# A change to a kernel

A Trainium2 kernel in raw Bass for eight cores. Each change is traced through the code before it is run; then its result is given, and at the end why.

## The inputs

From the reference program:

~~~python
D_MODEL = 2048
BATCH = 1
SEQ = 256
DEPTH = 1
MEM_LEN = 256
EPS = 1e-6
SGU_HEADS = 8
SGU_DIM = 128
SGU_CHUNK = 128
SGU_WIDTH = SGU_HEADS * SGU_DIM
DIFF_HEADS = 8
DIFF_QK_DIM = 64
DIFF_V_DIM = 128
DIFF_WIDTH = DIFF_HEADS * DIFF_V_DIM
DIFF_QK_WIDTH = DIFF_HEADS * 2 * DIFF_QK_DIM
Q_BLOCK = 128
MIX_WIDTH = SGU_WIDTH + DIFF_WIDTH
IN_WIDTH = 2 * SGU_WIDTH + 2 * DIFF_QK_WIDTH + DIFF_WIDTH
REL_BUCKETS = 32
REL_MAX_DIST = 128
CROSS_HEADS = 4
CROSS_HEAD_DIM = D_MODEL // CROSS_HEADS
PEER_HEADS = 8
PEER_NKEYS = 128
PEER_N_EXPERTS = PEER_NKEYS * PEER_NKEYS
PEER_QDIM = 256
PEER_HALF = PEER_QDIM // 2
PEER_TOPK = 16
PEER_CHUNK = 128
kernel_name = "hybrid_sgu_diffattn_peer_layer"
~~~

The reference program's inputs, by name, type and shape, before any split over the cores:

~~~text
x: float32 [1, 256, 2048]
mem: float32 [1, 256, 2048]
norm_mix_g: float32 [1, 2048]
w_in: float32 [1, 2048, 5120]
sgu_norm_g: float32 [1, 8, 128]
sgu_w: float32 [1, 8, 128, 128]
sgu_b: float32 [1, 8, 128]
q_norm_g: float32 [1, 64]
k_norm_g: float32 [1, 64]
lambda_q1: float32 [1, 64]
lambda_k1: float32 [1, 64]
lambda_q2: float32 [1, 64]
lambda_k2: float32 [1, 64]
diff_subln_g: float32 [1, 128]
rel_bias: float32 [32, 8]
w_out: float32 [1, 2048, 2048]
norm_cross_g: float32 [1, 2048]
norm_mem_g: float32 [1, 2048]
w_cq: float32 [1, 2048, 2048]
w_ckv: float32 [1, 2048, 4096]
cq_norm_g: float32 [1, 512]
ck_norm_g: float32 [1, 512]
w_co: float32 [1, 2048, 2048]
norm_ffn_g: float32 [1, 2048]
peer_wq: float32 [1, 2048, 2048]
peer_keys: float32 [1, 8, 2, 128, 128]
peer_u: float32 [1, 16384, 2048]
peer_v: float32 [1, 16384, 2048]
~~~

## The kernel

This version passes the check below. Parts that the changes do not touch are left out, as marked.

~~~python
from contextlib import ExitStack
import concourse.bass as bass
from concourse import mybir
ALU = mybir.AluOpType
ACT = mybir.ActivationFunctionType
AX = mybir.AxisListType
F32 = mybir.dt.float32
F32R = mybir.dt.float32r
U32 = mybir.dt.uint32
P = 128
CORES = 8
D = 2048
KC = D // P
TOK = 256
OWN = TOK // CORES
NB = 512
PAIR = 2
UNITS = KC // PAIR
EPS = 1e-6
DIFF_H, DIFF_D, DIFF_V = 8, 64, 128
SGU_H, SGU_D = 8, 128
CROSS_H, CROSS_D = 4, 512
PH, NK, TOPK = 8, 128, 16
LAM_INIT = 0.2
NEG = -1.0e30
LOW = -3.0e38
SPAN = 160
BUCKETS = 32
RAW = 22
NH = 3
LEAD = NH - 1
SLOTS = 11
ULEAD = 6
ULEAD_LAST = 2
EARLY = 8
ROUNDS = 2
AFTER = 34
PICKS = ROUNDS * TOPK
SEGMENTS = ("k0 k0", "k1 q0 q1 k1 q0 q1", "v0 v1 v0 v1", "u0 u1 u0 u1", "d0 d1 c0 d0 c0 d1",
            "o0 c1 o1 o0 c1 o1", "o2 c2 o3 o2 c2 o3", "c3 x0 x0 c3 x1 x1",
            *(f"{b} {b}" for b in ("x2", "x3", "y0", "y1", "y2", "y3", "w0", "w1", "w2", "w3", "p0", "p1", "pause", "p2", "p3")))
STEPS, _next = [], {}
for _b in " ".join(SEGMENTS).split():
    for _ in range(4):
        _r = _next.get(_b, 0)
        _next[_b] = _r + 1
        STEPS.append(None if _b == "pause" else (_b, _r))
SCHEDULE = [unit for unit in STEPS if unit]
AT = {unit: g for g, unit in enumerate(SCHEDULE)}
END = {unit[0]: g for g, unit in enumerate(STEPS) if unit and unit[1] == UNITS - 1}
K0_LATE = 9
ORDER = sorted(END, key=lambda b: END[b] + K0_LATE * (b == "k0"))
NUM = {name: n for n, name in enumerate(ORDER)}
OWN_BLOCKS = [b for b in ORDER if b[0] in "qudoxywp"]
TURN = {name: n for n, name in enumerate(OWN_BLOCKS)}
SOURCE = {"u": ("w_in", 0), "v": ("w_in", 2), "q": ("w_in", 4), "k": ("w_in", 6), "d": ("w_in", 8),
          "c": ("w_ckv", 0), "y": ("w_ckv", 4), "o": ("w_out", 0), "x": ("w_cq", 0), "w": ("w_co", 0), "p": ("peer_wq", 0)}
BANK, BEFORE = {}, {}
_last = {}
for _b in ORDER:
    BANK[_b] = 5 if _b == "k0" else 0 if _b[0] in "kc" else 2 + sum(o[0] not in "kc" for o in BANK) % 2
    BEFORE[_b] = _last.get(BANK[_b])
    _last[BANK[_b]] = _b
WIDE = 2
STREAM = [(b, r) for b, r in SCHEDULE if r % WIDE == 0]
PLACE = {(b, r + j): WIDE * i + j for i, (b, r) in enumerate(STREAM) for j in range(WIDE)}
SPLIT = "kcv"
SPLITS = []
for _b, _r in SCHEDULE:
    if _b in ("k0", "c0"):
        SPLITS.append(("x" if _b == "k0" else "m", _b, _r))
    if _b[0] in SPLIT:
        SPLITS.append(("w", _b, _r))
NTH_SPLIT = {key: n for n, key in enumerate(SPLITS)}
SPLIT_UNITS = [(b, r) for kind, b, r in SPLITS if kind == "w"]
NTH_UNIT = {unit: n for n, unit in enumerate(SPLIT_UNITS)}
BY_STEP, _n = [], 0
for _unit in SCHEDULE:
    _n += _unit[0][0] in SPLIT
    BY_STEP.append(_n)
G_MIX, G_MEM, G_CROSS, G_FFN = 0, 16, 32, 48
CQG, CKG, QG, KG, SUBG, SGG, MASK, SGB, WS, LAMB = 64, 68, 72, 73, 74, 75, 83, 115, 371, 627
SMALL = 883
class Steps:
    def __init__(self, eng, sem):
        self.eng, self.sem, self.n = eng, sem, 0
    def done(self, ins):
        ins.then_inc(self.sem, 1)
        self.n += 1
        return self.n
    def settle(self):
        self.eng.wait_ge(self.sem, self.n)
    def run(self, ins):
        self.done(ins)
        self.settle()
def hybrid_layer(nc, x_rows, x_own, mem, small, onehot, rel_bias, w_in, w_ckv, w_out, w_cq, w_co, peer_wq,
# ... lines 97 to 99 left out
    with ctx:
        def sb(name, shape, dt=F32):
            return ctx.enter_context(nc.sbuf_tensor(name, shape, dt))
        def sem(name):
            return ctx.enter_context(nc.semaphore(name))
        with nc.sbuf_tensor("hn_hi", [P, KC, TOK], F32R) as hn_hi, nc.sbuf_tensor("hn_lo", [P, KC, TOK], F32R) as hn_lo:
            pass
        place = sb("place", [P, 2 * KC * TOK])
        second = sb("second", [P, 6144])
        kd = second[:, 0:2048].rearrange("p (m c) -> p m c", m=2)
        v = second[:, 2048:3072]
        qz = second[:, 3072:4096].rearrange("p (h c) -> p h c", c=P)
        kT = second[:, 4096:6144].rearrange("p (h k) -> p h k", k=TOK)
        squares, v_squares = second[:, 4096:6144], second[:, 0:1024]
        x_squares = squares.rearrange("p (k c) -> p k c", c=P)
        mem_squares = second[:, 0:2048].rearrange("p (k c) -> p k c", c=P)
        k_m = second[:, 0:2048].rearrange("p (b m c) -> p b m c", b=2, m=2)
        kT_m = second[:, 2048:6144].rearrange("p (k m) -> p k m", m=TOK)
        seen = second[:, 2048:6144].rearrange("p (k n) -> p k n", n=DIFF_H * OWN)
        with nc.sbuf_tensor("w_lo", [P, RAW, PAIR * NB], F32R) as w_lo:
            pass
        raw = sb("raw", [P, RAW, PAIR * NB])
        with nc.sbuf_tensor("w_hi", [P, NH, PAIR * NB], F32R) as w_hi:
# ... lines 123 to 127 left out
        keysT = natural[:, D:2 * D].rearrange("p (a k) -> p a k", k=NK)
        spare = [t % (RAW // WIDE) for t in range(len(STREAM) - RAW // WIDE, len(STREAM) - 8)]
        slots = [a[:, n * D:(n + 1) * D] for a, which in ((place, range(4)), (second, (1, 2)), (third, (0,))) for n in which]
        slots += [raw[:, WIDE * n:WIDE * (n + 1)].rearrange("p s c -> p (s c)") for n in spare]
# ... lines 132 to 134 left out
        bias = sb("bias", [P, 4, 2, P])
        logit = sb("logit", [P, 4, TOK])
        aT = sb("aT", [P, 2, DIFF_H, OWN])
        h, hg, stat = (sb(n, [P, KC, OWN]) for n in ("h", "hg", "stat"))
# ... lines 139 to 172 left out
        chosen = pick[:, 704:736]
        cand = logit[:].rearrange("p a b -> p (a b)")[:, 0:256]
        cand_left = logit[:].rearrange("p a b -> p (a b)")[:, 256:512]
        same = logit[:].rearrange("p a b -> p (a b)")[:, 512:768].rearrange("p (k a) -> p k a", a=TOPK)
        index_f, index = sb("index_f", [P, PICKS]), sb("index", [P, PICKS], U32)
        gate, act_u, gsum = sb("gate", [P, PICKS]), sb("act_u", [P, PICKS]), sb("gsum", [P, 4])
        picked = sb("picked", [P, 4, OWN])
        res = y[:, 0]
        ps = [ctx.enter_context(nc.psum_tensor(f"ps{i}", [P, NB], F32)) for i in range(8)]
        raw_in = [sem(f"raw_in{s}") for s in range(RAW // WIDE)]
        hi_done, lo_done, used, evac = sem("hi_done"), sem("lo_done"), sem("used"), sem("evac")
        turned, turn_read = sem("turned"), sem("turn_read")
        gain_in = sem("gain_in")
        small_in, own_in, keys_in = sem("small_in"), sem("own_in"), sem("keys_in")
        x_in, early_in = [sem(f"x_in{j}") for j in range(5)], [sem(f"early_in{j}") for j in range(WIDE)]
        mem_in = [sem(f"mem_in{j}") for j in range(2)]
        x_turned, mem_turned = sem("x_turned"), sem("mem_turned")
        consts, sels, ident_in = sem("consts"), sem("sels"), sem("ident_in")
        dve_step, act_step, pool_step = sem("dve_step"), sem("act_step"), sem("pool_step")
        own_sums, own_mean = sem("own_sums"), sem("own_mean")
        x_norm, own_root = sem("x_norm"), sem("own_root")
        mem_norm = sem("mem_norm")
        own_gained = sem("own_gained")
        hot_in, toep_ps, toep_sb, toep_out, bias_in = sem("hot_in"), sem("toep_ps"), sem("toep_sb"), sem("toep_out"), sem("bias_in")
        lam_sum, lam_exp = sem("lam_sum"), sem("lam_exp")
        k_squared, k_ready, k_turned, k_out = sem("k_squared"), sem("k_ready"), sem("k_turned"), sem("k_out")
        q_squared, q_mean, q_ready = sem("q_squared"), sem("q_mean"), sem("q_ready")
        v_squared, v_ready, gating_ps = sem("v_squared"), sem("v_ready"), sem("gating_ps")
        u_scaled, u_gelu, gated = sem("u_scaled"), sem("u_gelu"), sem("gated")
        score_ps, logit_max, probs, weights, aT_ps, aT_out = (sem(n) for n in ("score_ps", "logit_max", "probs", "weights", "aT_ps", "aT_out"))
        seen_ps, seen_out_a, seen_out_d, d_turned = sem("seen_ps"), sem("seen_out_a"), sem("seen_out_d"), sem("d_turned")
        o_squared, o_mean, o_ready = sem("o_squared"), sem("o_mean"), sem("o_ready")
        c_sums, c_ready, c_turned, c_out_a, c_out_d = (sem(n) for n in ("c_sums", "c_ready", "c_turned", "c_out_a", "c_out_d"))
        h_added, h_gained, h_sums, h_mean, h_norm = (
            [sem(f"{n}{i}") for i in (1, 2)] for n in ("h_added", "h_gained", "h_sums", "h_mean", "h_norm"))
        xq_squared, xq_mean, xq_ready, x_score, x_max, x_exp, x_prob, x_pT, x_pT_out, x_ctx, x_ctx_g = (
            sem(n) for n in ("xq_squared", "xq_mean", "xq_ready", "x_score", "x_max", "x_exp", "x_prob", "x_pT", "x_pT_out",
                             "x_ctx", "x_ctx_g"))
        x_root, k_sum, k_root, q_root, v_sum, v_root, mem_root, o_root, c_root, xq_root = (
            sem(n) for n in ("x_root", "k_sum", "k_root", "q_root", "v_sum", "v_root", "mem_root", "o_root", "c_root", "xq_root"))
        h_root = [sem(f"h_root{i}") for i in (1, 2)]
        att_sum = sem("att_sum")
        copied, x4_ps, x4_out = sem("copied"), sem("x4_ps"), sem("x4_out")
        pq_ready, sub_ps, sub_out, indexed, gate_in, gate_exp = (sem(n) for n in ("pq_ready", "sub_ps", "sub_out", "indexed", "gate_in", "gate_exp"))
        rows_in = [sem(f"rows_in{s}") for s in range(SLOTS)]
        dotted, gelued, spread_out, summed, finished = (sem(n) for n in ("dotted", "gelued", "spread_out", "summed", "finished"))
        bank_summed = sem("bank_summed")
        res_out = sem("res_out")
        toep_rows = nc.dram_tensor("toep_rows", [DIFF_H, 2 * SPAN], F32, kind="Internal").ap()
        def each_unit(stream, end, side):
            for g, unit in enumerate(STEPS + [None] * AFTER):
                if unit:
                    stream(*unit)
                for name in ORDER:
                    if 0 <= g - END[name] - 1 < AFTER:
                        side(name, g - END[name] - 1)
                if unit and unit[1] == UNITS - 1:
                    end(unit[0])
        LAST_HN = max(AT[b, UNITS - 1] for b in ORDER if b[0] in "kv")
        MEM_FROM = AT["d1", 3]
        HN_UNITS = BY_STEP[LAST_HN]
        def split_ahead(name, r):
            g = AT[name, r]
            n = min(BY_STEP[g] + LEAD, HN_UNITS if g < MEM_FROM else len(SPLIT_UNITS))
            return NTH_SPLIT[("w", *SPLIT_UNITS[n - 1])]
        gathers, n_u = [], 0
        for n in range(PICKS):
            lead = max(ULEAD_LAST, ULEAD - n // 6)
            while n_u < min(n + lead, PICKS):
                gathers.append(("u", n_u))
                n_u += 1
            gathers.append(("v", n))
        DOTS = {("p1", 10 + 2 * n): n for n in range(EARLY - 1)} | {("p3", 3): EARLY - 1}
        GELUS = {(b, r + 1): n for (b, r), n in DOTS.items()}
        turn_of = {g: i for i, g in enumerate(gathers)}
        def landed(eng, b, r):
            i = PLACE[b, r] // WIDE
            if i == 0:
                eng.wait_ge(early_in[r], 16)
                return
            eng.wait_ge(raw_in[i % (RAW // WIDE)], 16 * (i // (RAW // WIDE) + (i % (RAW // WIDE) > 0)))
        def seen_bank(n):
            return ps[(5, 6, 0, 1)[n % 4]]
        def turned_bank(kind, r):
            return ps[r % 4 if kind == "x" else 5 + r % 2]
        block = ctx.enter_context(nc.Block())
        @block.sync
        def _(sp):
            sp.dma_start(smalls[:, 0:KC], small[:, 0:KC]).then_inc(gain_in, 16)
            for i, (b, r) in enumerate(STREAM):
                if i >= RAW // WIDE:
                    b0, r0 = STREAM[i - RAW // WIDE]
                    sp.wait_ge(used, AT[b0, r0 + WIDE - 1] + 1)
                name, first = SOURCE[b[0]]
                at = PLACE[b, r] % RAW
                if i == 0:
                    for j in range(WIDE):
                        sp.dma_start(natural[:, 512 * j:512 * (j + 1)], x_rows[0][:, 512 * j:512 * (j + 1)]).then_inc(x_in[j], 16)
                        sp.dma_start(raw[:, at + j], sources[name][first * UNITS // WIDE][:, j]).then_inc(early_in[j], 16)
                    continue
                if b == "k0":
                    j = r // WIDE
                    sp.dma_start(natural[:, 1024 * j:1024 * (j + 1)], x_rows[j]).then_inc(x_in[j + 1], 16)
                sp.dma_start(raw[:, at:at + WIDE], sources[name][((first + int(b[1])) * UNITS + r) // WIDE]).then_inc(raw_in[i % (RAW // WIDE)], 16)
                if (b, r) == ("k0", 2):
                    sp.dma_start(smalls[:, KC:], small[:, KC:]).then_inc(small_in, 16)
                if (b, r) == ("k0", 4):
                    sp.dma_start(h[:], x_own).then_inc(own_in, 16)
                if (b, r) == ("w0", 6):
                    sp.wait_ge(x_ctx, CROSS_H)
                    sp.dma_start(keysT, keys).then_inc(keys_in, 16)
            sp.wait_ge(res_out, 1)
            sp.dma_start(out, res).then_inc(finished, 16)
            sp.wait_ge(finished, 16)
        @block.gpsimd
        def _(pool):
            g = Steps(pool, pool_step)
            g.run(pool.memset(relb[:], NEG))
            pool.dma_start(relb[0:BUCKETS], rel_bias).then_inc(hot_in, 16)
            pool.dma_start(hot, onehot).then_inc(hot_in, 16)
            g.run(pool.memset(ident[:], 0.0))
            pool.affine_select(out=ident[:], in_=ident[:], compare_op=ALU.not_equal, fill=1.0, base=0,
                               pattern=[[-1, P]], channel_multiplier=1).then_inc(ident_in, 1)
            for a, value in ((ones_d, 1.0 / D), (ones_v, 1.0 / DIFF_V), (ones_c, 1.0 / CROSS_D), (ones_h, 0.0), (eps, EPS)):
                g.run(pool.memset(a[:], value))
            for c in range(2):
                rows = slice(64 * c, 64 * c + 64)
                g.run(pool.memset(ones_h[rows, rows], 1.0 / DIFF_D))
            g.run(pool.iota(iota[:], pattern=[[1, TOPK]], base=0, channel_multiplier=0, allow_small_or_imprecise_dtypes=True))
            g.run(pool.memset(coef_c, 1.0))
            pool.memset(qz.rearrange("p h c -> p (h c)"), 0.0).then_inc(consts, 1)
            pool.wait_ge(own_in, 16)
            g.run(pool.tensor_tensor(sqo[:], h[:], h[:], ALU.mult))
            g.run(pool.tensor_tensor(sqo[:, 0:8], sqo[:, 0:8], sqo[:, 8:16], ALU.add))
            g.run(pool.tensor_tensor(sqo[:, 0:4], sqo[:, 0:4], sqo[:, 4:8], ALU.add))
            g.run(pool.tensor_tensor(sqo[:, 0:2], sqo[:, 0:2], sqo[:, 2:4], ALU.add))
            pool.tensor_tensor(sqo[:, 0], sqo[:, 0], sqo[:, 1], ALU.add).then_inc(own_sums, 1)
            pool.wait_ge(toep_sb, 1)
            pool.dma_start(toep_rows, toep).then_inc(toep_out, 16)
            pool.wait_ge(toep_out, 16)
            for a in range(4):
                for s in range(2):
                    pool.dma_start(bias[OWN * a:OWN * (a + 1), :, s],
                                   bass.AP(tensor=toep_rows.tensor, offset=(a // 2) * 2 * SPAN + s * SPAN,
                                           ap=[[1, OWN], [4 * SPAN, 4], [1, P]])).then_inc(bias_in, 16)
            pool.wait_ge(evac, NUM["k1"] + 1)
            pool.wait_ge(x_root, 1)
            for m in range(2):
                pool.tensor_tensor(squares[:, m * 1024:(m + 1) * 1024], kd[:, m], kd[:, m], ALU.mult).then_inc(k_squared, 1)
            pool.wait_ge(evac, NUM["v1"] + 1)
            pool.wait_ge(k_turned, 2)
            pool.tensor_tensor(v_squares, v, v, ALU.mult).then_inc(v_squared, 1)
            for j in range(2):
                pool.wait_ge(seen_ps, 4 * (j + 1))
                pool.dma_start(natural[:, D * j:D * (j + 1)], mem[j]).then_inc(mem_in[j], 16)
            def squares_of(n, cleared):
                for b in range(4):
                    c = slice(4 * b, 4 * b + 4)
                    pool.wait_ge(h_added[n], b + 1)
                    if b == 0:
                        pool.wait_ge(*cleared)
                    g.run(pool.tensor_tensor(sqo[:, c], h[:, c], h[:, c], ALU.mult))
                    if b:
                        g.run(pool.tensor_tensor(sqo[:, 0:4], sqo[:, 0:4], sqo[:, c], ALU.add))
                g.run(pool.tensor_tensor(sqo[:, 0:2], sqo[:, 0:2], sqo[:, 2:4], ALU.add))
                pool.tensor_tensor(sqo[:, 0], sqo[:, 0], sqo[:, 1], ALU.add).then_inc(h_sums[n], 1)
            squares_of(0, (own_mean, 1))
            squares_of(1, (h_mean[0], 1))
            pool.wait_ge(used, AT["p1", UNITS - 1] + 1)
            for i, (kind, n) in enumerate(gathers):
                pool.wait_ge(indexed, n // TOPK + 1)
                if i == SLOTS - 1:
                    pool.wait_ge(x4_out, 4)
                if i >= SLOTS:
                    before, m = gathers[i - SLOTS]
                    pool.wait_ge(dotted if before == "u" else summed, m + 1)
                pool.indirect_dma_start(out=slots[i % SLOTS], out_offset=None, in_=peer_u if kind == "u" else peer_v,
                                        in_offset=bass.IndirectOffsetOnAxis(ap=index[:, n:n + 1], axis=0)).then_inc(rows_in[i % SLOTS], 16)
        @block.scalar
        def _(act):
            st = Steps(act, act_step)
            nxt = [0]
            def hi_up_to(last):
                while nxt[0] <= last:
                    kind, b, r = SPLITS[nxt[0]]
                    if kind == "w":
                        landed(act, b, r)
                        n = NTH_UNIT[b, r]
                        if n >= NH:
                            act.wait_ge(used, AT[SPLIT_UNITS[n - NH]] + 1)
                        act.activation(w_hi[:, n % NH], raw[:, PLACE[b, r] % RAW], ACT.Copy).then_inc(hi_done, 1)
                    else:
                        if nxt[0] == 0:
                            act.wait_ge(gain_in, 16)
                        if kind == "m" and r == 0:
                            act.wait_ge(used, LAST_HN + 1)
                        act.wait_ge(x_turned if kind == "x" else mem_turned, r + 1)
                        gain = G_MIX if kind == "x" else G_MEM
                        for c in range(PAIR):
                            k = PAIR * r + c
                            ins = act.activation(hn_hi[:, k], turned_bank(kind, r)[:, c * TOK:(c + 1) * TOK], ACT.Copy, scale=smalls[:, gain + k:gain + k + 1])
                        ins.then_inc(hi_done, 1)
                    nxt[0] += 1
            def stream(name, r):
                hi_up_to(split_ahead(name, r))
                if name == "q0" and r in (1, 2):
                    for j in range(5):
                        act.wait_ge(x_in[j], 16)
                    st.run(act.activation(x_squares, rows_of[:, :, r - 1], ACT.Square, accum_out=ssx[:, r - 1:r]))
                if name == "q0" and r == 3:
                    act.wait_ge(consts, 1)
                    root(rsx[:], ssx, 1.0 / D).then_inc(x_root, 1)
                if name == "c0" and r in (2, 3):
                    m = r - 2
                    if m == 0:
                        act.wait_ge(v_sum, 1)
                        act.wait_ge(k_turned, 4)
                        act.wait_ge(mem_in[0], 16)
                        act.wait_ge(mem_in[1], 16)
                    st.run(act.activation(mem_squares, rows_of[:, :, m], ACT.Square, accum_out=mss[:, m:m + 1]))
                if name == "c0" and r == 4:
                    root(rsm[:], mss, 1.0 / D).then_inc(mem_root, 1)
            def copy_out(name):
                kind, b = name[0], int(name[1])
                bank = BANK[name]
                act.wait_ge(used, AT[name, UNITS - 1] + 1)
                if name in TURN:
                    if TURN[name] >= 2:
                        act.wait_ge(turned, TURN[name] - 1)
                    cols = P if kind == "d" else NB
                    act.activation(y[:, TURN[name] % 2, 0:cols], ps[bank][:, 0:cols], ACT.Copy).then_inc(evac, 1)
                elif kind == "v":
                    act.activation(v[:, b * NB:(b + 1) * NB], ps[bank][:], ACT.Gelu, scale=rsx[:, 0:1]).then_inc(evac, 1)
                else:
                    if name == "c0":
                        act.wait_ge(mem_norm, 1)
                    for m in range(2):
                        to, rs = (k_m[:, b % 2, m], rsm) if kind == "c" else (kd[:, m, b * NB:(b + 1) * NB], rsx)
                        ins = act.activation(to, ps[bank + m][:], ACT.Copy, scale=rs[:, m:m + 1])
                    ins.then_inc(evac, 1)
            def end(name):
                if name != "k0":
                    copy_out(name)
            def side(name, r):
                kind, b = name[0], int(name[1])
                if name == "k0":
# ... lines 419 to 424 left out
                    if r == 2:
                        act.wait_ge(toep_ps, 1)
                        act.activation(toep, ps[4][0:DIFF_H, 0:2 * SPAN], ACT.Copy).then_inc(toep_sb, 1)
                if name == "k1" and r in (12, 14):
                    m = (r - 12) // 2
                    for a in range(2):
                        act.wait_ge(k_turned, 2 * m + a + 1)
                        act.activation(kT[:, 4 * a:4 * a + 4, m * P:(m + 1) * P], ps[5 + a][:].rearrange("p (h k) -> p h k", h=4),
                                       ACT.Copy).then_inc(k_out, 1)
                if name == "k1" and r == 6:
                    act.wait_ge(k_sum, 2)
# ... lines 436 to 449 left out
                if name == "q1" and r == 23:
                    act.wait_ge(aT_ps, 1)
                    for kt in range(2):
                        ins = act.activation(aT[:, kt].rearrange("p h t -> p (h t)"), ps[5][:, kt * TOK:(kt + 1) * TOK], ACT.Copy, scale=rsx[:, kt:kt + 1])
                    ins.then_inc(aT_out, 1)
                if name == "q1" and r in (24, 26, 28, 30):
                    act.wait_ge(seen_ps, r - 24 + 1)
                    for c in range(PAIR):
                        k = PAIR * (r - 24) + c
                        ins = act.activation(seen[:, k], seen_bank(r - 24)[:, c * TOK:(c + 1) * TOK], ACT.Copy, scale=smalls[:, G_MIX + k:G_MIX + k + 1])
                    ins.then_inc(seen_out_a, 1)
                if name == "u1":
# ... lines 462 to 474 left out
                if kind == "c" and r == 6:
                    act.wait_ge(c_turned, 2 * b + 1)
                    act.activation(kT_m[:, 4 * b:4 * b + 2].rearrange("p a m -> p (a m)"), ps[5][:], ACT.Copy).then_inc(c_out_a, 1)
                if name in ("o3", "w3") and r == 7:
                    i = 0 if kind == "o" else 1
                    act.wait_ge(h_mean[i], 1)
                    root(rso[:, 1 + i], ps[7][:, 96:96 + OWN]).then_inc(h_root[i], 1)
                if kind == "x" and r == 6:
                    act.wait_ge(xq_mean, b + 1)
                    root(rq[:, 0:OWN], ps[7][:, 64:64 + OWN]).then_inc(xq_root, 1)
                if kind == "x":
                    if r == 8:
                        act.wait_ge(x_max, b + 1)
                        act.activation(cp, ps[6][0:OWN, 0:TOK], ACT.Exp, bias=cst[:, 0:1], accum_out=cst[:, 1:2]).then_inc(x_exp, 1)
                    if r == 11:
                        act.wait_ge(x_pT, b + 1)
                        if b == 2:
                            act.wait_ge(x_ctx, 2)
                        for m in range(2):
                            ins = act.activation(pT[:, m, b % 2 * OWN:(b % 2 + 1) * OWN], ps[7][:, m * OWN:(m + 1) * OWN], ACT.Copy, scale=rsm[:, m:m + 1])
                        ins.then_inc(x_pT_out, 1)
                if name == "p1" and r in (5, 6, 7, 8):
                    n = r - 5
                    act.wait_ge(x4_ps, n + 1)
                    act.activation(x4[:, n * NB:(n + 1) * NB], ps[n % 2][:], ACT.Copy).then_inc(x4_out, 1)
                if name in ("p1", "p3") and r == 4:
                    act.wait_ge(sub_ps, 8 * (b // 2 + 1))
                    for c in range(2):
                        ins = act.activation(sc[:, c], ps[6 + c][:, 0:NK], ACT.Copy)
                    ins.then_inc(sub_out, 1)
                if (name, r) in GELUS:
                    gelu(GELUS[name, r])
                if (name, r) in (("p1", 6), ("p3", 5)):
                    R = b // 2
                    act.wait_ge(gate_in, R + 1)
                    act.activation(gate[:, R * TOPK:(R + 1) * TOPK], gate[:, R * TOPK:(R + 1) * TOPK], ACT.Exp,
                                   accum_out=gsum[:, R:R + 1]).then_inc(gate_exp, 1)
            def gelu(n):
                act.wait_ge(dotted, n + 1)
                act.activation(act_u[:, n:n + 1], act_u[:, n:n + 1], ACT.Gelu).then_inc(gelued, 1)
            def root(dst, mean, scale=1.0):
                return act.activation(dst, mean, ACT.Sqrt, bias=eps[:, 0:1], scale=scale)
            act.wait_ge(gain_in, 16)
            st.run(act.activation(tmp[:, 88:89], smalls[:, 0:1], ACT.Copy))
            hi_up_to(NTH_SPLIT["w", "k0", LEAD - 1])
            each_unit(stream, end, side)
            for n in range(EARLY, PICKS):
                gelu(n)
        @block.vector
        def _(dve):
            st = Steps(dve, dve_step)
            TT, TS, STT = dve.tensor_tensor, dve.tensor_scalar, dve.scalar_tensor_tensor
            nxt = [0]
            def lo_up_to(last):
                while nxt[0] <= last:
                    kind, b, r = SPLITS[nxt[0]]
                    dve.wait_ge(hi_done, nxt[0] + 1)
                    if kind == "w":
                        at = PLACE[b, r] % RAW
                        TT(w_lo[:, at], raw[:, at], w_hi[:, NTH_UNIT[b, r] % NH].bitcast(F32), ALU.subtract).then_inc(lo_done, 1)
                    else:
                        gain = G_MIX if kind == "x" else G_MEM
                        for c in range(PAIR):
                            k = PAIR * r + c
                            ins = STT(hn_lo[:, k], turned_bank(kind, r)[:, c * TOK:(c + 1) * TOK], smalls[:, gain + k:gain + k + 1],
                                      hn_hi[:, k].bitcast(F32), ALU.mult, ALU.subtract)
                        ins.then_inc(lo_done, 1)
                    nxt[0] += 1
            def stream(name, r):
                lo_up_to(split_ahead(name, r))
                if name == "c0" and r == 5:
                    dve.wait_ge(mem_root, 1)
                    inverse(rsm[:]).then_inc(mem_norm, 1)
                if name == "k0" and r == 7:
                    dve.wait_ge(own_in, 16)
                    TT(hg[:], h[:], spread(smalls[:, G_MIX:G_MIX + KC], OWN), ALU.mult).then_inc(own_gained, 1)
                if name == "q0":
                    start(r)
                if name == "q0" and r == 3:
                    dve.wait_ge(x_root, 1)
                    inverse(rsx[:]).then_inc(x_norm, 1)
            junk = logit[:].rearrange("p (b a) m -> p b (a m)", b=2)
            def spread(a, n):
                return a.unsqueeze(2).to_broadcast([P, a.shape[1], n])
            def over(a, n):
                return a.unsqueeze(1).to_broadcast([P, n, a.shape[1]])
            def turned_in(name):
                dve.wait_ge(turned, TURN[name] + 1)
                return ps[4][:, 0:P].rearrange("p (c t) -> p c t", t=OWN)
            def inverse(a):
                return dve.reciprocal(a, a)
            def start(r):
                if r == 1:
                    dve.wait_ge(consts, 1)
                    for c in range(2):
                        TT(sel[:, c * OWN:(c + 1) * OWN], ident[:, 2 * c * OWN:(2 * c + 1) * OWN],
# ... lines 571 to 586 left out
            def residual(name, i, gain):
                b = int(name[1])
                c = slice(4 * b, 4 * b + 4)
                both = turned_in(name)
                if i == 0 and b == 0:
                    dve.wait_ge(own_sums, 1)
                TT(h[:, c], both, h[:, c], ALU.add).then_inc(h_added[i], 1)
                dve.wait_ge(h_added[i], b + 1)
                TT(hg[:, c], h[:, c], spread(smalls[:, gain + 4 * b:gain + 4 * b + 4], OWN), ALU.mult).then_inc(h_gained[i], 1)
            def top8(n, vals, left, top_, idx):
                part = slice(8 * n, 8 * n + 8)
                st.run(dve.max(top_[:, part], vals))
                st.done(dve.max_index(idx[:, part], top_[:, part], vals))
                if n == 0:
                    st.run(dve.match_replace(left, top_[:, part], vals, LOW))
# ... lines 602 to 634 left out
            def dot(n):
                i = turn_of["u", n]
                if n == 0:
                    dve.wait_ge(x4_out, 4)
                dve.wait_ge(rows_in[i % SLOTS], 16 * (i // SLOTS + 1))
                row = slots[i % SLOTS]
                dve.tensor_tensor_reduce(row, row, x4, 1.0, 0.0, ALU.mult, ALU.add, act_u[:, n:n + 1]).then_inc(dotted, 1)
            def side(name, r):
# ... lines 643 to 696 left out
                if name == "q1" and r in (24, 26, 28, 30):
                    dve.wait_ge(seen_ps, r - 24 + 2)
                    for c in range(PAIR):
                        k = PAIR * (r - 24 + 1) + c
                        ins = TS(seen[:, k], seen_bank(r - 24 + 1)[:, c * TOK:(c + 1) * TOK], smalls[:, G_MIX + k:G_MIX + k + 1], None, ALU.mult)
                    ins.then_inc(seen_out_d, 1)
                if kind == "d" and r == 2:
# ... lines 704 to 712 left out
                if name == "q1" and r == 19:
                    dve.wait_ge(probs, 1)
                    st.run(dve.reciprocal(sm, sm))
                    st.run(TS(sm, sm, coef_c, None, ALU.mult))
                    TT(logit[:], logit[:], spread(sm, TOK), ALU.mult).then_inc(weights, 1)
                if name == "u1":
                    if r == 3:
# ... lines 720 to 766 left out
                if kind == "x":
                    if r == 8:
                        dve.wait_ge(x_score, b + 1)
                        dve.tensor_reduce(cst[:, 0:1], ps[6][0:OWN, 0:TOK], AX.X, ALU.max, negate=True).then_inc(x_max, 1)
                        dve.wait_ge(x_exp, b + 1)
                        st.run(dve.reciprocal(cst[:, 2:3], cst[:, 1:2]))
                        TS(cp, cp, cst[:, 2:3], None, ALU.mult).then_inc(x_prob, 1)
                    if b % 2 and r in (13, 15):
                        s = (r - 13) // 2
                        dve.wait_ge(x_ctx, b + s)
                        chunks = slice(8 * s, 8 * s + 8)
                        TT(ctx_g[b // 2][:, chunks], ps[5][:].rearrange("p (k t) -> p k t", t=2 * OWN),
                           spread(smalls[:, G_MEM + 8 * s:G_MEM + 8 * s + 8], 2 * OWN), ALU.mult).then_inc(x_ctx_g, 1)
                if kind == "y" and r == 2:
                    dve.tensor_copy(stat[:, 4 * b:4 * b + 4], turned_in(name)).then_inc(att_sum, 1)
                if name == "w3" and r == 8:
                    dve.wait_ge(h_norm[1], 1)
                    st.run(TT(sqo[:], hg[:], over(rso[:, 2], KC), ALU.mult))
                    dve.tensor_copy(copies.rearrange("p k (g t) -> p k g t", t=OWN),
                                    sqo[:].unsqueeze(2).to_broadcast([P, KC, 4, OWN])).then_inc(copied, 1)
                if kind == "p":
                    R = b // 2
                    if r == 2:
                        both = turned_in(name)
                        if R:
                            dve.wait_ge(sub_ps, 8)
                        for odd in range(2):
                            g = 2 * (b % 2) + odd
                            TT(pq[:, g], both[:, 2 * odd:2 * odd + 2], over(rso[:, 2], 2), ALU.mult).then_inc(pq_ready, 1)
                    if b == 1 and r in (5, 6, 8):
                        for s in {5: (0, 1, 2, 3), 6: (4, 5, 6), 8: (7,)}[r]:
                            pick_step(0, s)
                    if b == 3 and r == 5:
                        for s in range(8):
                            pick_step(1, s)
                if (name, r) in DOTS:
                    dot(DOTS[name, r])
                if (name, r) == ("p3", 4):
                    for n in range(4):
                        coefficients(n)
            def coefficients(n):
                dve.wait_ge(gelued, n + 1)
                if n >= 4:
                    dve.wait_ge(summed, n - 3)
                TS(picked[:, n % 4], four[:], act_u[:, n:n + 1], gate[:, n:n + 1], ALU.mult, ALU.mult).then_inc(spread_out, 1)
            dve.wait_ge(gain_in, 16)
            lo_up_to(NTH_SPLIT["w", "k0", LEAD - 1])
            each_unit(stream, lambda name: None, side)
            for n in range(4, PICKS):
                if n >= EARLY:
                    dot(n)
                coefficients(n)
            dve.wait_ge(bank_summed, 1)
            dve.tensor_copy(res, ps[0][:]).then_inc(res_out, 1)
        @block.tensor
        def _(pe):
            def turn_rows(kind, r):
                for c in range(PAIR):
                    k = PAIR * r + c
                    if kind == "x":
                        pe.wait_ge(x_in[k // 2 if k < 4 else k // 4 + 1], 16)
                    else:
                        pe.wait_ge(mem_in[k // 8], 16)
                    for m in range(2):
                        at = c * TOK + m * P
                        ins = pe.transpose(turned_bank(kind, r)[:, at:at + P], rows_of[:, k, m], ident[:])
                ins.then_inc(x_turned if kind == "x" else mem_turned, 1)
            def stream(name, r):
                kind, b = name[0], int(name[1])
                bank, u = BANK[name], AT[name, r]
                if r == 0 and BEFORE[name]:
                    pe.wait_ge(evac, NUM[BEFORE[name]] + 1)
                if name == "q0" and r == 0:
                    pe.wait_ge(own_gained, 1)
                if name == "c0" and r == 0:
                    pe.wait_ge(seen_out_a, 4)
                    pe.wait_ge(seen_out_d, 4)
                if kind == "d":
                    pe.wait_ge(seen_out_d if r % 2 else seen_out_a, r // 2 + 1)
                if name == "o0" and r in (0, 4):
                    pe.wait_ge(gated if r == 0 else o_ready, 1)
                if name in ("x0", "p0") and r % 2 == 0:
                    pe.wait_ge(h_gained[0 if kind == "x" else 1], r // 2 + 1)
                if name == "w0" and r % 2 == 0:
                    pe.wait_ge(att_sum, r // 2 + 1)
                if kind == "y" and r in (0, 4):
                    pe.wait_ge(x_ctx_g, b // 2 * 2 + r // 4 + 1)
                i = PLACE[name, r]
                if kind in SPLIT:
                    pe.wait_ge(lo_done, NTH_SPLIT["w", name, r] + 1)
                else:
                    landed(pe, name, r)
                for kk in range(PAIR):
                    k = PAIR * r + kk
                    if kind in SPLIT:
                        wh, wl = (a[:, n, kk * NB:(kk + 1) * NB] for a, n in ((w_hi, NTH_UNIT[name, r] % NH), (w_lo, i % RAW)))
                        for m in range(1 if kind == "v" else 2):
                            o, sh, sl = ps[bank + m][:], hn_hi[:, k, m * P:(m + 1) * P], hn_lo[:, k, m * P:(m + 1) * P]
                            pe.matmul(o, sh, wh, start=(k == 0), stop=False)
                            pe.matmul(o, sh, wl, start=False, stop=False)
                            ins = pe.matmul(o, sl, wh, start=False, stop=(k == KC - 1))
# ... lines 868 to 885 left out
            def turn_free(a):
                name = OWN_BLOCKS[a - 1]
                kind, b = name[0], int(name[1])
                pe.wait_ge(*{"q": (turn_read, b + 1), "u": (u_scaled, b + 1), "d": (d_turned, b + 1), "o": (h_added[0], b + 1), "w": (h_added[1], b + 1),
                             "x": (xq_squared, b + 1), "y": (att_sum, b + 1), "p": (pq_ready, 2 * b + 2)}[kind])
# ... lines 891 to 903 left out
            def side(name, r):
# ... lines 905 to 933 left out
                if name == "q1" and r == 14:
                    pe.wait_ge(q_ready, 4)
                    pe.wait_ge(k_out, 4)
                    for h in range(DIFF_H):
                        o = ps[6 + h // 4][:, h // 2 % 2 * TOK:(h // 2 % 2 + 1) * TOK]
                        ins = pe.matmul(o, qz[:, h], kT[:, h], start=(h % 2 == 0), stop=(h % 2 == 1))
                    ins.then_inc(score_ps, 1)
                if name == "q1" and r == 23:
                    pe.wait_ge(weights, 1)
                    for kt in range(2):
                        for a in range(4):
                            at = kt * TOK + a * 2 * OWN
                            ins = pe.matmul(ps[5][:, at:at + 2 * OWN], logit[:, a, kt * P:(kt + 1) * P], sel[:], start=True, stop=True)
                    ins.then_inc(aT_ps, 1)
                if name == "q1" and r in (24, 26, 28, 30):
                    for n in (r - 24, r - 24 + 1):
# ... lines 950 to 952 left out
                        for c in range(PAIR):
                            k = PAIR * n + c
                            for m in range(2):
                                ins = pe.matmul(seen_bank(n)[:, c * TOK:(c + 1) * TOK], rows_of[:, k, m], aT[:, m].rearrange("p h t -> p (h t)"),
                                                start=(m == 0), stop=(m == 1))
                        ins.then_inc(seen_ps, 1)
# ... lines 959 to 961 left out
                if kind == "c" and r == 5:
# ... lines 963 to 968 left out
                    for a in range(2):
                        for c in range(2):
                            for m in range(2):
                                at = c * TOK + m * P
                                ins = pe.transpose(ps[5 + a][:, at:at + P], k_m[:, b % 2, m, (2 * a + c) * P:(2 * a + c + 1) * P], ident[:])
                        ins.then_inc(c_turned, 1)
# ... lines 975 to 986 left out
                if kind == "x":
                    if r == 7:
# ... lines 989 to 993 left out
                        for c in range(4):
                            ins = pe.matmul(ps[6][0:OWN, 0:TOK], cq[:, c], kT_m[:, 4 * b + c], start=(c == 0), stop=(c == 3))
                        ins.then_inc(x_score, 1)
                    if r == 10:
# ... lines 998 to 1034 left out
            each_unit(stream, lambda name: None, side)
            pe.wait_ge(evac, len(ORDER))
            pe.wait_ge(x4_out, 4)
            for k in range(KC):
                q = slice(OWN * (k // 4), OWN * (k // 4 + 1))
                pe.matmul(ps[0][q, k % 4 * P:(k % 4 + 1) * P], h[:, k], ident[:], start=(k % 4 == 0), stop=False)
            for n in range(PICKS):
                i = turn_of["v", n]
                pe.wait_ge(spread_out, n + 1)
                pe.wait_ge(rows_in[i % SLOTS], 16 * (i // SLOTS + 1))
                for s in range(4):
                    ins = pe.matmul(ps[0][OWN * s:OWN * (s + 1)], picked[:, n % 4], slots[i % SLOTS][:, s * NB:(s + 1) * NB], start=False, stop=(n == PICKS - 1))
                ins.then_inc(summed if n < PICKS - 1 else bank_summed, 1)
def kernel(**inputs):
    import numpy as np
# ... lines 1050 to 1052 left out
    def projection(w):
        return np.ascontiguousarray(w.reshape(UNITS // WIDE, WIDE, PAIR, P, w.shape[1] // NB, NB).transpose(4, 0, 3, 1, 2, 5).reshape(
            -1, P, WIDE, PAIR * NB))
    def columns(g):
        return g.reshape(-1, P).T
    def transposed(x):
        return x.T.reshape(KC, P, -1).transpose(1, 0, 2)
    def by_chunk(x):
        return x.reshape(2, P, KC, P).transpose(1, 2, 0, 3).reshape(P, -1)
    def pieces(x, many):
        return np.ascontiguousarray(by_chunk(x).reshape(P, many, -1).transpose(1, 0, 2))
# ... lines 1064 to 1071 left out
    def on_all(v):
        return np.broadcast_to(v.reshape(1, -1), (P, v.size))
    maps = []
    for core in range(CORES):
# ... lines 1076 to 1083 left out
        small = np.concatenate([
            columns(a["norm_mix_g"][0]), columns(a["norm_mem_g"][0]), columns(a["norm_cross_g"][0]), columns(a["norm_ffn_g"][0]),
            columns(a["cq_norm_g"][0]), columns(a["ck_norm_g"][0]), columns(np.tile(a["q_norm_g"][0], 2)), columns(np.tile(a["k_norm_g"][0], 2)),
# ... lines 1087 to 1094 left out
    args = {k[3:]: nc.dram_tensor(k, v.shape, mybir.dt.from_np(v.dtype), kind="ExternalInput").ap() for k, v in maps[0].items()}
    out = nc.dram_tensor("out", (P, NB), F32, kind="ExternalOutput").ap()
    hybrid_layer(nc, out=out, **args)
    r = run_bass_kernel_spmd(nc, maps, core_ids=list(range(CORES)))
    rows = [r.results[c]["out"].reshape(4, OWN, NB).transpose(1, 0, 2).reshape(OWN, D)[::-1] for c in range(CORES)]
    return np.concatenate(rows).reshape(1, TOK, D)
~~~

## The check

Each version is built for the chip and then run in the instruction-level simulator with its race detector on. The run must end, and the outputs must be finite and agree with the reference within bounds. A version can fail by a data race, a semaphore race, a deadlock, NaN or inf, wrong values, a read of memory that it has not written, or a refusal by the build. The simulator fills memory that was never written with NaN and refuses most reads of bytes that still belong to an earlier tile.

## Change 1, to the kernel above

~~~diff
--- before.py
+++ after.py
@@ -32,6 +32,8 @@
 SLOTS = 11
 ULEAD = 6
 ULEAD_LAST = 2
+CLOSE = 24
+UNDER_WAY = 4
 EARLY = 8
 ROUNDS = 2
 AFTER = 34
@@ -217,7 +219,7 @@
         rows_in = [sem(f"rows_in{s}") for s in range(SLOTS)]
         dotted, gelued, spread_out, summed, finished = (sem(n) for n in ("dotted", "gelued", "spread_out", "summed", "finished"))
         bank_summed = sem("bank_summed")
-        res_out = sem("res_out")
+        res_out, res_half = sem("res_out"), sem("res_half")
         toep_rows = nc.dram_tensor("toep_rows", [DIFF_H, 2 * SPAN], F32, kind="Internal").ap()
         def each_unit(stream, end, side):
             for g, unit in enumerate(STEPS + [None] * AFTER):
@@ -282,8 +284,8 @@
                     sp.wait_ge(x_ctx, CROSS_H)
                     sp.dma_start(keysT, keys).then_inc(keys_in, 16)
             sp.wait_ge(res_out, 1)
-            sp.dma_start(out, res).then_inc(finished, 16)
-            sp.wait_ge(finished, 16)
+            sp.dma_start(out[:, 0:TOK], res[:, 0:TOK]).then_inc(finished, 16)
+            sp.wait_ge(finished, 32)
         @block.gpsimd
         def _(pool):
             g = Steps(pool, pool_step)
@@ -346,6 +348,8 @@
                 if i >= SLOTS:
                     before, m = gathers[i - SLOTS]
                     pool.wait_ge(dotted if before == "u" else summed, m + 1)
+                if i >= len(gathers) - CLOSE:
+                    pool.wait_ge(rows_in[(i - UNDER_WAY) % SLOTS], 16 * ((i - UNDER_WAY) // SLOTS + 1))
                 pool.indirect_dma_start(out=slots[i % SLOTS], out_offset=None, in_=peer_u if kind == "u" else peer_v,
                                         in_offset=bass.IndirectOffsetOnAxis(ap=index[:, n:n + 1], axis=0)).then_inc(rows_in[i % SLOTS], 16)
         @block.scalar
@@ -520,6 +524,10 @@
             each_unit(stream, end, side)
             for n in range(EARLY, PICKS):
                 gelu(n)
+            act.wait_ge(bank_summed, 1)
+            act.activation(res[:, TOK:], ps[0][:, TOK:], ACT.Copy).then_inc(res_half, 1)
+            act.wait_ge(res_half, 1)
+            act.dma_start(out[:, TOK:], res[:, TOK:]).then_inc(finished, 16)
         @block.vector
         def _(dve):
             st = Steps(dve, dve_step)
@@ -817,7 +825,7 @@
                     dot(n)
                 coefficients(n)
             dve.wait_ge(bank_summed, 1)
-            dve.tensor_copy(res, ps[0][:]).then_inc(res_out, 1)
+            dve.tensor_copy(res[:, 0:TOK], ps[0][:, 0:TOK]).then_inc(res_out, 1)
         @block.tensor
         def _(pe):
             def turn_rows(kind, r):
~~~

### Trace

1. The diff, hunk by hunk.
 - Constants `CLOSE = 24` and `UNDER_WAY = 4` are added.
 - A semaphore `res_half` is added beside `res_out`.
 - Sync: the output DMA shrinks to columns 0:256 of `out` and `res`, and the closing wait becomes `finished >= 32`.
 - Pool: for `i >= len(gathers) - CLOSE`, there is a further wait on `rows_in[(i - UNDER_WAY) % SLOTS]`.
 - Scalar: at the end there is a wait on `bank_summed`, an `activation` from `ps[0][:, TOK:]` to `res[:, TOK:]`, a wait on `res_half`, and a DMA to `out[:, TOK:]` incrementing `finished`.
 - Vector: the final copy shrinks to columns 0:256 of `ps[0]` and `res`.

2. Gather throttle, by numbers. `PICKS` is 32, so `gathers` holds 32 "u" and 32 "v" entries, 64 in all. The new wait starts at i = 40.
 - i = 40: gather 36, slot 36 % 11 = 3, value 16*(36//11 + 1) = 64. Slot 3 was used by gathers 3, 14, 25 and 36, four times 16 = 64. The count agrees.
 - i = 52: gather 48, slot 4, value 16*5 = 80. Gathers 4, 15, 26, 37, 48 give 80.
 - i = 63: gather 59, slot 4, value 16*6 = 96. Gathers 4, 15, 26, 37, 48, 59 give 96.

3. Can different increments meet this wait? The next user of the slot of gather i-4 is gather i+7, issued later on the same Pool stream. The previous user, i-15, was consumed before i-4 was issued, because Pool waited for `dotted` or `summed` of that gather. Each of those consumers had itself waited for the full `rows_in` count. So at the new wait only gather i-4 can be unfinished on that semaphore, and it was its sole DMA in flight. The full multiple of 16 means landed. No semaphore race arises here.

4. Can the throttle form a cycle? It waits on a DMA that Pool has already issued. That DMA needs only `index` and the table in DRAM, and nothing from a later gather. It ends by itself. The wait only delays the issue of gather i, so consumers wait longer, and the older `dotted`/`summed` wait is unchanged in its demands. No deadlock follows.

5. The `finished` semaphore. Sync's DMA adds 16 and Scalar's DMA adds 16. The only wait is `sp.wait_ge(finished, 32)`. Two DMAs share one semaphore, which the Trainium skill's DMA page warns about when an intermediate value is awaited. Here 32 is the full sum, so no partial mixture of the two can reach it. Both halves have landed when it passes. Columns 0:256 and 256:512 are disjoint and cover `out` of width `NB` = 512.

6. Does either half leave before it is written? Sync waits for `res_out >= 1`, attached to the Vector copy of 0:256. Scalar waits for `res_half >= 1`, attached to its own activation on 256:512, which is the needed same-engine completion wait before its DMA. Each DMA reads only its own half. Both orders are closed.

7. Is `res` free for the Scalar write? `res = y[:, 0]`. The 26 own blocks alternate between the two halves of `y`: p2 has turn 24 and uses half 0, p3 has turn 25 and uses half 1. The readers of `y` in `turn` are partly left out, but the p2 result is consumed by Vector after `turned`, and `pq_ready` of p3 comes before the index chain on which all of round 1 depends. TensorE finishes matmuls in program order, and `bank_summed` is attached to the last one, so reads of `y` by earlier TensorE instructions have ended. The Scalar write is ordered behind them.

8. Legality. `ACT.Copy` from fp32 PSUM to fp32 SBUF with 128 partitions and 256 columns is legal, and a DMA from the Scalar queue is a plain SBUF-to-DRAM copy. The source is SBUF, not PSUM. `res_half` is one more semaphore; the printed count is below the 256 on the core, of which some are reserved. No SBUF is added.

9. Is all of `ps[0]` final when read? The last matmul loop for n = 31 has `ins.then_inc(... bank_summed, 1)` on s = 3, the last of the four. The s = 0..2 matmuls precede it in program order and complete in that order. `bank_summed` receives exactly one increment, and two engines wait for 1. Neither wait clears it. So the values are complete for both readers.

10. What orders the two readers of `ps[0]` against each other? Vector: `dve.wait_ge(bank_summed, 1)` then `dve.tensor_copy(res[:, 0:TOK], ps[0][:, 0:TOK])`. Scalar: `act.wait_ge(bank_summed, 1)` then `act.activation(res[:, TOK:], ps[0][:, TOK:], ACT.Copy)`. Both waits are met by the same increment. `ps[0]` is one tensor `[P, NB]` in fp32, 512*4 = 2048 bytes per partition, exactly one bank. Columns 0:256 are bytes 0..1023 and columns 256:512 are bytes 1024..2047 of that same bank, on all 128 partitions, hence all four quadrants.

11. Could some earlier dependency separate them? Vector's last act before the wait is `coefficients(31)`, which needs `gelued >= 32`. Scalar's last `gelu(31)` needs `dotted >= 32`. Both come before matmul 31, so both engines are idle at the wait when `bank_summed` fires. After it, Vector increments `res_out`, seen by Sync only, and Scalar increments `res_half`, seen by Scalar only. There is no edge in either direction. The two reads start nearly together and last hundreds of nanoseconds each.

12. Is a read beside a read harmless here? The bytes are disjoint, so ordinary byte overlap gives nothing. The Trainium skill's PSUM page states that any two of TensorE, ScalarE and VectorE on one bank and quadrant at once raise a collision, ScalarE-read with VectorE-read and disjoint columns of the bank included, with wrong data in the colliding reads. The printed code elsewhere keeps the engines apart: `seen_bank` gives Scalar the even turns in banks 5 and 0 and Vector the odd turns in banks 6 and 1; in block x, Scalar's Exp on `ps[6]` waits for `x_max` from Vector's reduction on that bank; and the `hn_lo` subtraction waits for `hi_done`. The new pair has no such separation.

13. Weighing. The throttle, the output semaphore and the DMA halves close. The one open place is the pair of final reads of bank 0, which overlap on practically every schedule because one increment releases both idle engines. The data would be right by value if only bytes were compared, so a pass remains possible should the detector look only at overlapping bytes or ignore two reads. The forecast is a PSUM bank conflict between the ScalarE and VectorE reads of `ps[0]`.

Verdict before the run: it fails with a data race (chance of passing: 30 in 100).

### Result

The version failed with a data race.

~~~text
PsumBankConflict: PSUM bank conflict (core 0): Activation READ(ps0) and the earlier DVE READ(ps0) both use PSUM bank 0, partitions 0-31, and nothing orders them: the earlier instruction is DVE instruction #416 and engine Activation is only synchronized with DVE instructions through #415.
Prior Instruction I-2063 : DVE TensorCopy wait:S[bank_summed]>=1 out=[dt.float32@y_set:[[1024, 128], [1, 256]]] in=[dt.float32@ps0_set:[[512, 128], [1, 256]]]  update:S[res_out]++1
Current Instruction I-1315 : ACT Activation wait:S[bank_summed]>=1 out=[dt.float32@y_set+256:[[1024, 128], [1, 256]]] in=[dt.float32@ps0_set+256:[[512, 128], [1, 256]], 0, 1, 0] func=ActivationFunctionType.Copy  update:S[res_half]++1
~~~

## Trying a fix

Steps 10 to 12 found it: DVE #416, the copy of columns 0:256, and the Activation at offset 256 both read bank 0, partitions 0-31. Step 11's missing edge is the message's synchronization only through #415. Halving by partitions at 64 gives each engine its own quadrants and keeps both reads concurrent.

~~~diff
--- before.py
+++ after.py
@@ -285,5 +285,5 @@
                     sp.dma_start(keysT, keys).then_inc(keys_in, 16)
             sp.wait_ge(res_out, 1)
-            sp.dma_start(out[:, 0:TOK], res[:, 0:TOK]).then_inc(finished, 16)
+            sp.dma_start(out[0:64], res[0:64]).then_inc(finished, 16)
             sp.wait_ge(finished, 32)
         @block.gpsimd
@@ -526,7 +526,7 @@
                 gelu(n)
             act.wait_ge(bank_summed, 1)
-            act.activation(res[:, TOK:], ps[0][:, TOK:], ACT.Copy).then_inc(res_half, 1)
+            act.activation(res[64:P], ps[0][64:P, :], ACT.Copy).then_inc(res_half, 1)
             act.wait_ge(res_half, 1)
-            act.dma_start(out[:, TOK:], res[:, TOK:]).then_inc(finished, 16)
+            act.dma_start(out[64:P], res[64:P]).then_inc(finished, 16)
         @block.vector
         def _(dve):
@@ -826,5 +826,5 @@
                 coefficients(n)
             dve.wait_ge(bank_summed, 1)
-            dve.tensor_copy(res[:, 0:TOK], ps[0][:, 0:TOK]).then_inc(res_out, 1)
+            dve.tensor_copy(res[0:64], ps[0][0:64, :]).then_inc(res_out, 1)
         @block.tensor
         def _(pe):
~~~

Vector reads quadrants 0 and 1, Scalar quadrants 2 and 3, so no bank and quadrant is shared. The two 64-row halves cover all 128 rows, each DMA sends only rows its awaited copy wrote, and finished still reaches 32. The remaining risks are a detector that works by whole bank, though its message names partitions 0-31, and a fault in the gather throttle that this conflict hid. Chance of passing: 90 in 100.

The patched version passed the check.

The pass confirms that the detector accepts the two reads once they use different quadrants of bank 0. The patch cures the fault with no added order and keeps both copies and both DMAs; it gives up the column split for 64-row halves, each of which reaches 8 of the 16 SBUF ports. The gather throttle passed together with this patch, and the patched version was not run on a chip.

## Why change 1 failed

The message reports the breach, and the Trainium skill's PSUM page gives the rule in full: two engines may not use one bank and quadrant at once, reads against reads included, while different quadrants of one bank are allowed.

Before the change, Vector alone read the final `ps[0]`, behind `bank_summed`, so no second reader had to be kept away from it.

The fault is not only the detector's: the same page reports for trn2 that a ScalarE read overlapping a VectorE read on disjoint columns of a bank raises `PSUM_COLLISION`, and that colliding readers mostly get wrong data. That overlap is likely here, as one increment releases both engines; on a chip it was not run.

The trace in hindsight. The forecast was right. Step 10 decided it, with the single bank and the shared increment, step 11 with the missing edge, and step 12 supplied the rule on reads. Step 10 also counted all four quadrants, which is where the patched version separates the engines.

Steps 10, 11 and 12 hold. Recounted: 64 gathers; waits of 64, 80 and 96 at i = 40, 52 and 63; turns 24 and 25 for p2 and p3; 1024 bytes per column half.

Step 7 rested partly on left-out lines of `turn` and of the index chain. Step 13's doubt, whether the detector would ignore two reads of different bytes, is settled: it does not. The trace named no second fault, and the run of the patched version showed none.

To carry over. When a PSUM evacuation is split between ScalarE and VectorE, check that the parts lie in different banks or quadrants, or that a semaphore orders one engine's read behind the other's. Disjoint columns and a shared wait on the producer do not separate them.
